# A change to a kernel

A Trainium2 kernel in raw Bass. Each change is traced through the code before it is run; then its result is given, and at the end why.

## The inputs

From the reference program:

~~~python
D_MODEL = 1024
BATCH = 1
SEQ = 512
DEPTH = 1
D_MIX = D_MODEL
HEAD_DIM = 64
D_ATTN = D_MIX // 2
N_HEADS = D_ATTN // HEAD_DIM
D_CONV = D_MIX - D_ATTN
D_IN = 3 * D_ATTN + 2 * D_CONV
CONV_WIDTH = 31
DILATED_BRANCHES = ((128, 1), (512, 4), (2048, 16))
ATTN_BLOCK = 128
N_GROUPS = 4
EXPERTS_PER_GROUP = 8
N_EXPERTS = N_GROUPS * EXPERTS_PER_GROUP
TOP_K_INNER = 2
D_EXPERT = D_MODEL // 2
MOE_BLOCK = 256
NORM_EPS = 1e-6
N_MOD = 6
CHUNK = 64
Q_BLOCK = 128
N_META = 16
SB_HEADS = 8
SB_HEAD_DIM = 64
GLA_HEADS = 4
GLA_HEAD_DK = 128
GLA_HEAD_DV = 256
GATE_RANK = 16
GATE_TAU = 16.0
D_FF = 2816
CONV_W = 3
N_BRANCHES = 2
EPS = 1e-6
SB_WIDTH = SB_HEADS * SB_HEAD_DIM
GLA_K_WIDTH = GLA_HEADS * GLA_HEAD_DK
GLA_V_WIDTH = GLA_HEADS * GLA_HEAD_DV
IN_WIDTHS = (SB_WIDTH, SB_WIDTH, SB_WIDTH, GLA_K_WIDTH, GLA_K_WIDTH, GLA_V_WIDTH, GLA_V_WIDTH, GATE_RANK, N_BRANCHES * D_MODEL)
_drawn_inputs = setup_inputs
def setup_inputs(seed=0):
    out = dict(first_inputs(seed))
    for name, value in second_inputs(seed + 1).items():
        if name != "x":
            out[name + "_2"] = value
    return out
def setup_inputs(seed=0):
    import zlib
    import numpy as np
    out = dict(_drawn_inputs(seed))
    spreads = {}
    factors = {'b_mod': 2.709,
     'g_norm1': 5.246,
     'conv_b': 8.0,
     'conv_ln_g': 7.401,
     'conv_ln_b': 7.242,
     'g_norm2': 3.135,
     'b_router_group': 8.0,
     'b_router_expert': 7.546,
     'gla_head_norm_2': 4.907,
     'norm_mix_post_2': 3.483,
     'norm_ffn_pre_2': 3.2,
     'conv_b_2': 5.098,
     'norm_ffn_post_2': 4.93}
    for name, (base, spread) in spreads.items():
        noise = np.random.default_rng([zlib.crc32(name.encode()), seed]).standard_normal(out[name].shape)
        drawn = base * np.exp(spread * noise) if base else spread * noise
        out[name] = __import__('jax').numpy.asarray(drawn.astype(out[name].dtype))
    for name, factor in factors.items():
        out[name] = (out[name] * factor).astype(out[name].dtype)
    return out
~~~

## The kernel

This version passes the check below. Parts that the changes do not touch are left out, as marked.

~~~python
import math
from contextlib import ExitStack
import concourse.bass as bass
from concourse import mybir
ALU = mybir.AluOpType
ACT = mybir.ActivationFunctionType
F32 = mybir.dt.float32
I32 = mybir.dt.int32
F32R = mybir.dt.float32r
U32 = mybir.dt.uint32
AX_X = mybir.AxisListType.X
P = 128
D = 1024
KT = D // P
SEQ = 512
TT = SEQ // P
META = 16
L2 = SEQ + META
# ... lines 19 to 48 left out
def columns_chunk(w, c0, width=512):
    def make(slot):
        dst = slot[:, 0:KT * width].rearrange("p (k n) -> p k n", k=KT)
        return dst, w[:, c0:c0 + width].rearrange("(k p) n -> p k n", p=P)
    return make
def build_program(nc, a, out):
    ctx = ExitStack()
    with ctx:
        fixed = 24070
        fixed_mem = ctx.enter_context(nc.sbuf_tensor("fixed", [P, fixed], F32))
        psum = ctx.enter_context(nc.psum_tensor("psum", [P, 8, 512], F32))
# ... lines 60 to 71 left out
        before = region(P)
# ... lines 73 to 102 left out
        with nc.sbuf_tensor("first_block_memory", [P, 14576], F32) as arena:
            g["arena"] = arena
            with nc.sbuf_tensor("token_parts1", [P, 2, KT, SEQ], F32R) as hTP:
# ... lines 106 to 117 left out
        parts.weights = parts_memory[:, tokens2:].rearrange("p (s i n) -> p s i n", s=W_SLOTS, i=2)
        parts.spare = [flat[:, o:o + PIECE2] for o in (4224, 5248, 6272, 7296, 0, 1024, 2048, 3072)]
# ... lines 120 to 131 left out
        g["xP"] = ctx.enter_context(nc.sbuf_tensor("mix_parts", [P, 2, KT, L2], F32R))[:, :, :, :]
# ... lines 133 to 164 left out
class Mods:
# ... lines 166 to 183 left out
    def use(self, eng, c):
        eng.wait_ge(self.arrived[c % MOD_SLOTS], 16 * ((c - 4) // MOD_SLOTS + 1))
        return self.slots[c % MOD_SLOTS].rearrange("p (k n) -> p k n", k=KT)
# ... lines 187 to 194 left out
UW = SHIFTS * TAP_STEPS + SEQ
# ... lines 196 to 205 left out
def input_projection(g):
    nc, a, psum, arena = g["nc"], g["a"], g["psum"], g["arena"]
    mods, parts, small, hTP, res = g["mods"], g["parts1"], g["small"], g["hTP"], g["res"]
# ... lines 209 to 220 left out
    ti, tj = (arena[:, o + i:o + i + SEQ].bitcast(I32) for i in (384, 896))
    tf = arena[:, o + 1408:o + 1408 + SEQ]
# ... lines 223 to 239 left out
    IDLE_BANK, TURN_BANK, COLS_BANK, MOD_BANK, C_BANK = 0, 1, 2, 3, 4
    with ExitStack() as cx:
# ... lines 242 to 250 left out
        ready, taken = sem("projection_in_psum"), sem("projection_taken")
# ... lines 252 to 255 left out
        def _(pool):
# ... lines 257 to 264 left out
            pool.iota(ti, [[-1, SEQ]], base=SEQ - P, channel_multiplier=1).then_inc(iota_ok, 1)
# ... lines 266 to 275 left out
            pool.memset(uT[:, :, TAPS - 1 + SEQ:], 0.0).then_inc(zeroed, 1)
        @block.tensor
        def _(pe):
# ... lines 279 to 298 left out
            for k in range(4, KT):
                mod(k)
                idle_products(g, pe, IDLE_BANK, 1)
# ... lines 302 to 306 left out
            idle_products(g, pe, IDLE_BANK, 2)
            w = [parts.use(pe, n) for n in range(2)]
# ... lines 309 to 319 left out
            for n in range(2, 16):
                w = parts.use(pe, n)
# ... lines 322 to 328 left out
            for j in range(4):
                w = parts.use(pe, IV_AT + j)
# ... lines 331 to 337 left out
        def _(act):
# ... lines 339 to 345 left out
            def take(n):
                act.wait_ge(ready, n + 1)
                src, m = psum[:, n % 4 if n < 16 else 4 + n % 4, :], n % 4
                if n < 4:
                    act.activation(uT[:, m, TAPS - 1:TAPS - 1 + SEQ], src, ACT.Copy).then_inc(taken, 1)
                elif n < 8:
                    act.activation(y[:, m, :], src, ACT.Sigmoid).then_inc(taken, 1)
                elif n < 12:
                    act.activation(qT[:, m, :], src, ACT.Copy, scale=HD ** -0.5).then_inc(taken, 1)
                elif n < 16:
# ... lines 356 to 404 left out
        def _(dve):
# ... lines 406 to 410 left out
            def mod_steps(count):
                for n in range(mod_at[0], min(mod_at[0] + count, 8 * KT)):
                    c, k = 4 + n // KT, n % KT
                    w = mods.use(dve, c)
# ... lines 415 to 419 left out
            def gate(m):
                u = uT[:, m, TAPS - 1:TAPS - 1 + SEQ]
# ... lines 422 to 503 left out
def idle_products(g, pe, bank, count):
    for _ in range(count):
        pe.matmul(g["psum"][:, bank, :], g["ident"], g["constants"], start=True, stop=True)
# ... lines 507 to 515 left out
def attention_and_conv(g):
    nc, a, psum, arena = g["nc"], g["a"], g["psum"], g["arena"]
# ... lines 518 to 534 left out
    S_BANK, T_BANK, O_BANK, L_BANK, C_BANK, M_BANK = 0, 2, 4, 5, 6, 7
# ... lines 536 to 538 left out
    with ExitStack() as cx:
# ... lines 540 to 550 left out
        def _(pe):
# ... lines 552 to 560 left out
            def turn(s):
                i = s % TT
                for r in range(2):
# ... lines 564 to 566 left out
                    for j in range(i + 1):
                        last = pe.transpose(psum[:, T_BANK + r, j * P:(j + 1) * P], sc[:, s % 3, r, j * P:(j + 1) * P], ident)
# ... lines 569 to 577 left out
                            w = v[:, j, h * HD:(h + 1) * HD] if bank == O_BANK else ones[:, 0:HD]
                            last = pe.matmul(psum[HD * r:HD * r + HD, bank, j * P:], w, PT[pair % 2][:, r, j, j * P:],
                                             start=(j == 0), stop=(j == TT - 1))
                last.then_inc(o_ps, 1)
            def conv(n):
                m, step = divmod(n, TAP_STEPS)
                if step == 0:
                    pe.wait_ge(dg, m + 1)
                    pe.wait_ge(shift_in[shift_buffer(m)], 16 * SHIFTS * GROUPS_IN * (2 if m == 3 else 1))
                    if m >= 2:
                        pe.wait_ge(y_done, m - 1)
                for c in range(GROUPS_IN):
                    last = pe.matmul(psum[GROUP * c:GROUP * c + GROUP, C_BANK + m % 2, :], diag[:, m % 2, GROUPS_IN * step + c, :],
                                     shifted[shift_buffer(m)][:, c, SHIFTS * step:SHIFTS * step + SEQ],
                                     start=(step == 0), stop=(step == TAP_STEPS - 1))
                if step == TAP_STEPS - 1:
                    last.then_inc(c_ps, 1)
            def mean():
                pe.wait_ge(y_done, CM)
                for m in range(CM):
                    last = pe.matmul(psum[:, C_BANK, :], ones, y[:, m, :], start=(m == 0), stop=(m == CM - 1))
                last.then_inc(mean_ps, 1)
            def spread():
                for m in range(CM):
                    pe.wait_ge(sq, m + 1)
                    last = pe.matmul(psum[:, M_BANK, :], ones, squares[:, m, :], start=(m == 0), stop=(m == CM - 1))
                last.then_inc(var_ps, 1)
            def mod_rows(i):
                if i == 0:
                    pe.wait_ge(s_sb, 2 * STEPS)
                if i >= 2:
                    pe.wait_ge(rows_sb, i - 1)
# ... lines 610 to 615 stand in the diff
                for n in range(CONV_BY[s], CONV_BY[s + 1]):
                    conv(n)
                if s + 1 < STEPS:
                    scores(s + 1)
                if s >= 3 and (s - 3) % TT == TT - 1:
                    values((s - 3) // TT)
                if s == CONV_END + 1:
                    mean()
                if s == CONV_END + 3:
                    spread()
                if s >= STEPS:
                    mod_rows(2 * (s - STEPS))
# ... lines 628 to 633 stand in the diff
        @block.scalar
        def _(act):
            def exps(s):
                n = (s % TT + 1) * P
                for r in range(2):
                    u = 2 * s + r
                    act.wait_ge(mx, u + 1)
                    act.activation(sc[:, s % 3, r, 0:n], sc[:, s % 3, r, 0:n], ACT.Exp, bias=nmax[:, u:u + 1]).then_inc(e_ok, 1)
            def take_probs(s):
                pair, i = divmod(s, TT)
                if pair >= 2 and i == 0:
                    act.wait_ge(o_ps, pair - 1)
                for r in range(2):
                    act.wait_ge(pt_ps, 2 * s + r + 1)
                    act.activation(PT[pair % 2][:, r, 0:i + 1, i * P:(i + 1) * P],
                                   psum[:, T_BANK + r, 0:(i + 1) * P].rearrange("p (j n) -> p j n", j=i + 1), ACT.Copy).then_inc(pt_sb, 1)
            def take_conv(m):
                act.wait_ge(c_ps, m + 1)
                act.activation(y[:, m, :], psum[:, C_BANK + m % 2, :], ACT.Identity, bias=col(g, "conv_b")[:, m:m + 1]).then_inc(y_done, 1)
            def mod_rows(i):
                row, half = divmod(i, 2)
                out, src = modacc[:, 2048 + 512 * i:2560 + 512 * i], psum[:, S_BANK + half, :]
                if row in (1, 2):
                    act.wait_ge(rows_ps, 2 * row + 2)
                    out = modacc[:, 2048 + D * row:2048 + D * row + D].rearrange("p (k n) -> p n k", k=KT)[:, 64 * half:64 * half + 64, :]
                    src = src.rearrange("p (n k) -> p n k", k=KT)
                else:
                    act.wait_ge(rows_ps, i + 1)
                act.activation(out, src, ACT.Copy).then_inc(rows_sb, 1)
            for s in range(STEPS + 2):
                if s >= 2:
                    take_probs(s - 2)
# ... lines 666 to 683 left out
        def _(dve):
# ... lines 685 to 694 left out
            def scores(s):
                pair, i = divmod(s, TT)
                n = (i + 1) * P
                off = SEQ - n
# ... lines 699 to 746 left out
def output_and_routing(g, sem, dma_sem):
    nc, a, psum, late, dram = g["nc"], g["a"], g["psum"], g["late"], g["dram"]
# ... lines 749 to 799 left out
    ready, taken = sem("mix_in_psum"), sem("mix_taken")
# ... lines 801 to 832 left out
    def route_pe(pe):
# ... lines 834 to 839 left out
                if t:
                    pe.wait_ge(t_sb, 2 * t + half - 1)
                for k in range(4):
                    last = pe.transpose(psum[:, 4 + half, k * P:(k + 1) * P],
                                        h2[:, t, (4 * half + k) * P:(4 * half + k + 1) * P], ident)
                last.then_inc(t_ps, 1)
        def route(t):
            if t == 0:
                pe.wait_ge(loads, 16 * 5)
                pe.wait_ge(wr_ok, 2)
            for k in range(KT):
                if k in (0, 4):
                    pe.wait_ge(t_sb, 2 * t + 1 + k // 4)
                last = pe.matmul(psum[:, 6, t * RL:(t + 1) * RL], h2T[:, k, t * P:(t + 1) * P], wr[:, k, :],
                                 start=(k == 0), stop=(k == KT - 1))
            last.then_inc(r_ps, 1)
        def mixed(k):
            return mixA[:, k, :] if k < 4 else y[:, k - 4, :]
        def mix(i, ks):
            t, n = divmod(i, 2)
            for k in ks:
                last = pe.matmul(psum[:, i % 4, :], mixed(k)[:, t * P:(t + 1) * P], w[n][:, k, :],
                                 start=(k == 0), stop=(k == KT - 1))
            return last
        for i in range(4):
            mix(i, range(4))
        pe.wait_ge(conv_out, CM)
        for i in range(2 * TT):
            t, n = divmod(i, 2)
            if i >= 4:
                pe.wait_ge(taken, i - 3)
                mix(i, range(4))
# ... lines 872 to 877 stand in the diff
        turn(TT - 1)
        route(TT - 1)
        pe.wait_ge(both_ok, 1)
        rows = lambda x: x.rearrange("p t n -> p (t n)")
        pe.matmul(psum[:, 7, 0:P], g["before"], rows(both), start=True, stop=False)
        pe.matmul(psum[:, 7, 0:P], ones, rows(earlier), start=False, stop=True)
        pe.matmul(psum[:, 7, P:P + EXPERTS], ones, both[:, TT - 1, :], start=True, stop=False)
        pe.matmul(psum[:, 7, P:P + EXPERTS], ones, earlier[:, TT - 1, :], start=False, stop=True).then_inc(rank_ps, 1)
        idle_products(g, pe, 0, 2)
    def last_route_pe(pe):
        pe.wait_ge(column_ok, 1)
        pe.matmul(psum[0:1, 6, 0:MORE], expert_col, ident[:, 0:MORE], start=True, stop=True).then_inc(row_ps, 1)
    def route_act(act):
        act.wait_ge(vr, 1)
        act.activation(deviation, variance, ACT.Sqrt).then_inc(rt, 1)
        for m in range(CM):
            act.wait_ge(z_ok, m + 1)
            act.activation(y[:, m, :], y[:, m, :], ACT.Silu, bias=col(g, "conv_ln_b")[:, m:m + 1],
                           scale=col(g, "conv_ln_g")[:, m:m + 1]).then_inc(conv_out, 1)
        act.wait_ge(eps_ok, 1)
        for t in range(TT):
            act.wait_ge(x1, 2 * t + 2)
            act.activation(squares, res[:, t, :], ACT.Square, accum_out=ss[:, t:t + 1]).then_inc(ssq, 1)
            act.wait_ge(ssq, t + 1)
            act.activation(rstd[:, t:t + 1], ss[:, t:t + 1], ACT.Sqrt, bias=eps_col, scale=1.0 / D).then_inc(root, 1)
            for half in range(2):
                act.wait_ge(t_ps, 2 * t + half + 1)
                act.activation(h2T[:, 4 * half:4 * half + 4, t * P:(t + 1) * P],
                               psum[:, 4 + half, :].rearrange("p (k n) -> p k n", k=4), ACT.Copy).then_inc(t_sb, 1)
            act.activation(h2P[:, 0, t, :], h2[:, t, :], ACT.Copy).then_inc(h2_high, 1)
        act.wait_ge(neg_ok, 1)
        for t in range(TT):
# ... lines 910 to 1096 left out
def experts(g):
    nc, psum, dram, late, arena = g["nc"], g["psum"], g["dram"], g["late"], g["arena"]
# ... lines 1099 to 1125 left out
    with ExitStack() as cx:
# ... lines 1127 to 1204 left out
        def _(pe):
# ... lines 1206 to 1269 left out
            def select_first():
                def part_of_tile(u, part, t, bank, lo):
                    for i in range(2):
                        last = pe.matmul(psum[:, bank, lo:lo + BC], h2P[:, i, t, (2 * u + part) * P:(2 * u + part + 1) * P], pick[:, t, :],
# ... lines 1274 to 1433 left out
class Parts:
# ... lines 1435 to 1467 left out
        parts = [self.slot(p, part).rearrange("p (k n) -> p k n", k=k) for part in range(2)]
        return lambda part: parts[part]
    def use(self, pe, p):
        pe.wait_ge(self.low_ok, p + 1)
        return self.by_part(p)
# ... lines 1473 to 1479 left out
        c, _, _, before, _ = self.pieces[p]
        act.wait_ge(self.arrived[c % RAW_SLOTS], 16 * (c // RAW_SLOTS + 1))
        if before in self.done:
# ... lines 1483 to 1486 left out
    def low(self, dve, p):
        if p >= len(self.pieces):
            return
        dve.wait_ge(self.high_ok, p + 1)
        raw, high = self.views(p, 0)
        _, out = self.views(p, 1)
        dve.tensor_tensor(out, raw, high.bitcast(F32), ALU.subtract).then_inc(self.low_ok, 1)
    def new_phase(self):
        self.done, self.raw_done = {}, {}
def columns(w, c0, width=256):
    def make(slot):
        dst = slot[:, 0:KT * width].rearrange("p (k n) -> p k n", k=KT)
        return dst, w[:, c0:c0 + width].rearrange("(k p) n -> p k n", p=P)
    return make
def block_of_rows(w, r0, k, c0, width):
    def make(slot):
        dst = slot[:, 0:k * width].rearrange("p (k n) -> p k n", k=k)
        return dst, w[r0:r0 + k * P, c0:c0 + width].rearrange("(k p) n -> p k n", p=P)
    return make
def later_weights(g):
# ... lines 1507 to 1511 left out
        for cut, k, where, before in cuts:
# ... lines 1513 to 1515 left out
    def cut_of(k0, k, width):
        return lambda raw: raw[:, k0 * width:(k0 + k) * width].rearrange("p (k n) -> p k n", k=k)
# ... lines 1518 to 1553 left out
    assert len(pieces) == UP_AT
    for j in range(FM // 2):
# ... lines 1556 to 1558 left out
        for i in range(2):
            for c in (up, gate):
                n = len(pieces)
                before = n - 4 if n >= UP_AT + 4 else WO_AT + 2 + n - UP_AT
# ... lines 1563 to 1568 left out
MGLA_AT, MSB_AT, GOUT_AT, SBO_AT, WO_AT, UP_AT = 37, 45, 53, 61, 65, 73
DOWN_AT = UP_AT + 2 * FM
# ... lines 1571 to 1574 left out
def turned(pe, out, w, x, lo, width, k_tiles=KT, m0=0):
    for k in range(k_tiles):
        last = three(pe, out, lambda part: w(part)[:, k, m0:m0 + P], lambda part: x(part)[:, k, lo:lo + width],
                     k == 0, k == k_tiles - 1)
    return last
LEAD_GROUP = 32
def lead_rows(pe, g, out, p):
    parts, lead = g["parts"], g["lead"]
    parts.use(pe, p + 1)
# ... lines 1584 to 1597 left out
def combine(g, sem, dma_sem):
    a, psum, rows_memory, dram = g["a"], g["psum"], g["rows_memory"], g["dram"]
    res, meta, ident, small = g["res"], g["meta"], g["ident"], g["small"]
    parts, hnP, lead = g["parts"], g["hnP"], g["lead"]
# ... lines 1602 to 1617 left out
    BANKS = (0, 6, 4, 0, 2)
# ... lines 1619 to 1643 left out
    def place(part, i, half):
        n, c = (P, META + (i - 1) * P) if i else (META, 0)
        return (hnP[:, part, 4 * half:4 * half + 4, c:c + n],
                psum[:, BANKS[i] + half, :].rearrange("p (k n) -> p k n", k=4)[:, :, 0:n])
# ... lines 1648 to 1654 left out
    def finish_dve(dve):
        step = Steps(dve, dstep)
        def add(t):
            dve.wait_ge(mixed_ps, t + 1)
            for half in range(2):
                c = slice(512 * half, 512 * half + 512)
                last = dve.tensor_tensor(res[:, t, c], res[:, t, c], psum[:, BANKS[t + 1] + half, :], ALU.add)
# ... lines 1662 to 1737 left out
            if t < TT:
                first_half(t)
            if t >= 1:
                take(t)
            if t < TT:
                second_half(act, t)
    def finish_pe(pe, n):
        def project(m):
            w = parts.use(pe, Q_AT + m)
            turned(pe, psum[:, 4 + m, 0:HALF], w, lambda part: hnP[:, part], 0, HALF)
        def mix(t):
            bank = BANKS[t + 1]
            pe.wait_ge(y_in[t], 32)
            for k in range(2):
                for half in range(2):
                    pe.matmul(psum[:, bank + half, :], g["weight_diag"][:, 2 * t + k, :], y[:, 2 * t + k, 512 * half:512 * half + 512],
                              start=(k == 0), stop=False)
            if t == 0:
                pe.wait_ge(g["own_sb"], 1)
                pe.wait_ge(g["y_sb"], n + FIRST_MORE)
            for half in range(2):
                rows = slice(BR * half, BR * half + BR)
                last = pe.matmul(psum[:, bank + half, :], g["own_rows"][rows, t * P:(t + 1) * P], g["own_y"][rows, :],
                                 start=False, stop=True)
            last.then_inc(mixed_ps, 1)
        def turn(i):
            n = P if i else META
            src = hn[0:n, i % 2, :] if i else meta[0:n, :]
            pe.wait_ge(hn_ok, i + 1)
            for half in range(2):
                for k in range(4):
                    last = pe.transpose(psum[:, BANKS[i] + half, k * P:k * P + n],
# ... lines 1770 to 1781 stand in the diff
        pe.wait_ge(hn_low, 6)
        project(0)
        turn(3)
        project(1)
        turn(4)
        project(2)
        project(3)
    return prepare_sync, finish_sync, gather, gather_more, finish_pe, prepare_act, finish_act, mix_more, finish_dve
HISTORY = 2
UP_PARTS = ((META - HISTORY, 256 + HISTORY), (META + 256, 256))
Z_AT = {3: 0, 2: 128, 1: 384, 0: 768}
Z_META = 1280
Z_ALL = Z_META + L2
K_ROWS, LATER_KEYS = META + 2 * P, META + 2 * P
def stick_breaking(g):
    nc, a, psum, arena, big = g["nc"], g["a"], g["psum"], g["arena"], g["big"]
    parts, hnP, ones, upto, future = g["parts"], g["hnP"], g["ones"], g["upto"], g["future"]
    sbuf = big[:, 0:2 * Z_ALL].rearrange("p (i n) -> p i n", i=2)
    g["sbT"] = sbT = big[:, 8 * L2:12 * L2].rearrange("p (m n) -> p m n", m=4)
    g["gq"] = gq = big[:, 7656:7656 + 4 * L2].rearrange("p (h n) -> p h n", h=GH)
    q2 = arena[:, 0:8 * L2].rearrange("p (h n) -> p h n", h=HEADS)
    o = 8 * L2
    v = arena[:, o:o + 2560].rearrange("p (t n) -> p t n", t=TT + 1)
    o += 2560
    tail = arena[:, o:o + Z_ALL]
    o += Z_ALL
    zbuf = arena[:, o:o + 3 * Z_ALL].rearrange("p (i n) -> p i n", i=3)
    o += 3 * Z_ALL
    k2 = [src[:, at:at + K_ROWS] for src, at in [(big, 6336 + K_ROWS * n) for n in range(4)] +
          [(big, 2 * Z_ALL), (big, 2 * Z_ALL + K_ROWS), (big, 9768), (arena, o)]]
    x = lambda part: hnP[:, part]
    BANKS = [4, 5, 6, 7, 0, 1, 2, 3]
# ... lines 1814 to 1820 left out
    with ExitStack() as cx:
        sem, dma_sem = g["semaphores"](cx)
        ready, taken, zeroed = sem("sb_projection_in_psum"), sem("sb_projection_taken"), sem("sb_pads_set")
# ... lines 1824 to 1834 left out
        def _(pe):
            for n in range(EARLY):
                pe.nop().then_inc(ready, 1)
            def project(n):
                first, m, i = outputs[n]
                w = parts.use(pe, first + m)
                if n >= 8:
                    pe.wait_ge(taken, n - 7)
                lo, width = columns_of(first, i)
                turned(pe, psum[:, BANKS[n % 8], 0:width], w, x, lo, width).then_inc(ready, 1)
                if i == 1:
                    parts.read_by(first + m, ready, n + 1)
            def project_rows(r):
# ... lines 1848 to 1860 left out
                for j in range(2):
                    w = parts.use(pe, V_AT + 2 * c + j)
# ... lines 1863 to 1871 left out
            def linear_query(h):
                w = parts.use(pe, GQ_AT + h // 2)
# ... lines 1874 to 1876 left out
                turned(pe, psum[:, 6, META:META + HALF], w, x, (h % 2) * HALF, HALF).then_inc(q_ps, 1)
                if h % 2:
                    parts.read_by(GQ_AT + h // 2, q_ps, h + 1)
            def scores(h):
                for n, (i, r, bank, at) in enumerate(PIECES):
# ... lines 1882 to 1886 left out
                    elif i == "x":
                        out, k, q = psum[:, bank, :], k2[h][row, 0:P], q2[row, h, META:]
                    else:
                        t = int(i)
                        lo, first = META + t * P, (0, P, META, META + P)[t]
                        out, k, q = psum[:, bank, at:at + L2 - lo], k2[h][row, first:first + P], q2[row, h, lo:]
                    pe.matmul(out, k, q, start=True, stop=True).then_inc(z_ps, 1)
            def rest(h):
                s = sbuf[:, h % 2, :]
                pe.wait_ge(sp_ok, h + 1)
                for n, i in enumerate(RESTS):
# ... lines 1898 to 1902 left out
                    elif i == "x":
# ... lines 1904 to 1949 left out
        def _(act):
            def take_projection(n):
                first, m, half = outputs[n]
                act.wait_ge(ready, n + 1)
                bank = psum[:, BANKS[n % 8], :]
                lo, width = columns_of(first, half)
                for r in range(2):
                    src, h = bank[HD * r:HD * r + HD, :], 2 * m + r
                    if first == Q_AT:
                        for d in range(2):
                            last = act.activation(q2[HD * d:HD * d + HD, h, lo:lo + width], src[:, 0:width], ACT.Copy, scale=HD ** -0.5)
                    elif half == 0:
# ... lines 1962 to 1993 left out
            def take(h):
                lo = 64 * (h % 2)
                act.wait_ge(pv_ps, 3 * h + 2)
                act.activation(sbT[lo:lo + 64, h // 2, META:], psum[0:HD, 5, :], ACT.Copy).then_inc(pv_sb, 1)
                act.wait_ge(pv_ps, 3 * h + 3)
                act.wait_ge(q_ps, h + 1)
                act.activation(sbT[lo:lo + 64, h // 2, 0:META], psum[0:HD, 6, 0:META], ACT.Copy).then_inc(pv_sb, 1)
# ... lines 2001 to 2024 left out
        def _(dve):
# ... lines 2026 to 2028 left out
            def take_scores(h, n):
# ... lines 2030 to 2036 left out
                elif i == "x":
# ... lines 2038 to 2045 left out
            def add_other_keys(h):
                lo = 64 * (h % 2)
                dve.wait_ge(pv_ps, 3 * h + 2)
                dve.wait_ge(pv_sb, 3 * h + 1)
                out = sbT[lo:lo + 64, h // 2, META:]
# ... lines 2051 to 2061 left out
            def exponent(h, n):
# ... lines 2063 to 2065 left out
                if i == "m":
                    rows, lo, w = META, Z_META, META
                elif i == "x":
                    rows, lo, w = META, Z_META + META, 512
                else:
                    rows, lo, w = P, Z_AT[i], (TT - i) * P
                dve.tensor_tensor(s[0:rows, lo:lo + w], z[0:rows, lo:lo + w], psum[0:rows, bank, 0:w], ALU.subtract).then_inc(arg_ok, 1)
# ... lines 2073 to 2086 left out
            for h in range(HEADS):
# ... lines 2088 to 2098 left out
                elif h % 2 == 0:
# ... lines 2100 to 2105 left out
def gated_linear(g):
    nc, a, psum, arena, big, small = g["nc"], g["a"], g["psum"], g["arena"], g["big"], g["small"]
    parts, hnP, ones, ident = g["parts"], g["hnP"], g["ones"], g["ident"]
# ... lines 2109 to 2141 left out
    BANKS = [0, 1, 2]
# ... lines 2143 to 2159 left out
    with ExitStack() as cx:
        sem, dma_sem = g["semaphores"](cx)
        ready, taken, small_in = sem("gla_projection_in_psum"), sem("gla_projection_taken"), dma_sem("gate_weights_loaded")
# ... lines 2163 to 2185 left out
        def _(pe):
            def bank(n):
                if n >= len(BANKS):
                    pe.wait_ge(taken, n - len(BANKS) + 1)
                return psum[:, BANKS[n % len(BANKS)], :]
            w = parts.use(pe, LR_AT)
            for i in range(2):
                turned(pe, bank(LR + i)[:, 0:HALF], w, x, i * HALF, HALF).then_inc(ready, 1)
# ... lines 2194 to 2200 left out
            for h in range(GH):
                w = parts.use(pe, GK_AT + h)
                for i in range(2):
                    turned(pe, bank(GK + 2 * h + i)[:, 0:HALF], w, x, i * HALF, HALF).then_inc(ready, 1)
                parts.read_by(GK_AT + h, ready, GK + 2 * h + 2)
            pe.wait_ge(taken, 18)
            def level(n, l):
# ... lines 2208 to 2213 left out
                cut = lambda lo, n: slice(lo // share, (lo + n) // share)
# ... lines 2215 to 2222 left out
            def value_rows(r):
                c, t = row_outputs[r]
                if r >= len(BANKS) and row_outputs[r - len(BANKS)][1] == TT:
                    pe.wait_ge(lead_ok, row_outputs[r - len(BANKS)][0] + 1)
# ... lines 2227 to 2233 left out
                for j in range(2):
                    w = parts.use(pe, GV_AT + 2 * c + j)
# ... lines 2236 to 2261 left out
            for c, (c0, n) in enumerate(span):
# ... lines 2263 to 2278 left out
                w = parts.use(pe, GR_AT + c // 2)
                if c:
                    pe.wait_ge(gr_sb, c)
                lo, width = UP_PARTS[c % 2]
                turned(pe, psum[:, 7, 0:width], w, x, lo, width).then_inc(gr_ps, 1)
# ... lines 2284 to 2297 left out
        def _(act):
            step = Steps(act, astep)
            def take(n, dst, rows_, width, scale=1.0, func=ACT.Copy, bias=None):
                act.wait_ge(ready, n + 1)
                kw = {} if bias is None else {"bias": bias}
                act.activation(dst, psum[0:rows_, BANKS[n % 3], 0:width], func, scale=scale, **kw).then_inc(taken, 1)
# ... lines 2304 to 2357 left out
            for c, (c0, n) in enumerate(span):
# ... lines 2359 to 2376 left out
                width = UP_PARTS[c % 2][1]
                act.activation(gr[:, c, 0:width], psum[:, 7, 0:width], ACT.Copy).then_inc(gr_sb, 1)
# ... lines 2379 to 2382 left out
        def _(dve):
# ... lines 2384 to 2390 left out
                step(dve.scalar_tensor_tensor(out=masks[:, l, :], in0=xor, scalar=1.0, in1=g["before"], op0=ALU.is_equal,
                                              op1=ALU.mult))
# ... lines 2393 to 2434 left out
            def add_lead(c):
                n = ROWS + row_outputs.index((c, TT))
                dve.wait_ge(taken, n + 1)
                add_lead_rows(dve, step, v[0:META, TT, c * 256:(c + 1) * 256], psum[:, BANKS[n % 3], 0:256]).then_inc(lead_ok, 1)
# ... lines 2439 to 2504 left out
class PostNorm:
    def __init__(self, g, sem, small_at, meta_first=False):
        self.g, s, self.meta_first = g, g["small"], meta_first
        self.parts = s[:, small_at:small_at + 10].rearrange("p (t n) -> p t n", n=2)
        self.ss, self.rstd = s[:, small_at + 10:small_at + 15], s[:, small_at + 15:small_at + 20]
        self.sq, self.var, self.root, self.added = sem("row_squares"), sem("row_variance"), sem("row_root"), sem("rows_added")
# ... lines 2511 to 2516 left out
        for i, bank in enumerate(banks):
# ... lines 2518 to 2523 left out
    def dve(self, dve, step, t, banks, gain, tmp):
# ... lines 2525 to 2531 left out
        for i, bank in enumerate(banks):
            c = slice(512 * i, 512 * i + 512)
            step(dve.scalar_tensor_tensor(out=tmp[0:n, c], in0=self.g["psum"][0:n, bank, :], scalar=rstd, in1=gain[0:n, c],
                                          op0=ALU.mult, op1=ALU.mult))
        dve.tensor_tensor(rows, rows, tmp[0:n, 0:D], ALU.add).then_inc(self.added, 1)
FFN_BANKS = (2, 0, 3, 1, 4, 5)
WO_ORDER = [(j, n) for n in range(2) for j in range(4)]
WO_FIRST = [(0, 0), (1, 0), (2, 0), (0, 1), (3, 0), (1, 1), (2, 1), (3, 1)]
def mix_and_project(g):
    nc, a, psum, arena, big, small = g["nc"], g["a"], g["psum"], g["arena"], g["big"], g["small"]
    parts, hnP, xP, ident, sbT, oT = g["parts"], g["hnP"], g["xP"], g["ident"], g["sbT"], g["oT"]
# ... lines 2543 to 2552 left out
    BANKS = [0, 1, 2, 3]
    tokens, linear, stick = lambda i: hnP[:, i], lambda i: xP[:, i], lambda i: sbP[:, i]
# ... lines 2555 to 2557 left out
    bank = lambda n: psum[:, BANKS[n % 4], 0:UP_PARTS[n % 2][1]]
    gate_of = lambda n: tmp[:, n % 2, 0:UP_PARTS[n % 2][1]]
    with ExitStack() as cx:
        sem, dma_sem = g["semaphores"](cx)
        loads = dma_sem("mix_gain_loaded")
        ready, gate_ok, taken = sem("mixing_in_psum"), sem("gate_ready"), sem("mixing_taken")
# ... lines 2564 to 2570 left out
        post = PostNorm(g, sem, 360, meta_first=True)
# ... lines 2572 to 2580 left out
        def _(pe):
            def output(n, first, group, x, k_tiles=KT, tiles=1):
                m, i = divmod(n - group, 2)
                p = first + m // tiles
                w = parts.use(pe, p)
                before = n - len(BANKS)
                if before >= GOUT:
                    pe.wait_ge(taken, before - GOUT + 1)
                elif before >= EARLY:
                    pe.wait_ge(gate_ok, before + 1)
                turned(pe, bank(n), w, x, *UP_PARTS[i], k_tiles, (m % tiles) * P).then_inc(ready, 1)
                if i == 1 and m % tiles == tiles - 1:
                    parts.read_by(p, ready, produced(n))
            for n in range(EARLY, GLA):
                output(n, GR_AT, GR, tokens)
            for n in range(GLA, SBG):
                output(n, MGLA_AT, GLA, tokens)
            for n in range(SBG, GOUT):
                output(n, MSB_AT, SBG, tokens)
            pe.wait_ge(o_low, 16)
            for n in range(GOUT, SBO):
                output(n, GOUT_AT, GOUT, linear)
            pe.wait_ge(sb_low, 4)
            for n in range(SBO, END):
                output(n, SBO_AT, SBO, stick, 4, 2)
            pe.wait_ge(taken, END - GOUT)
            def turn(t):
                n = P if t else HISTORY
                pe.wait_ge(hn_ok, t + 1)
                for h in range(2):
                    if t >= 2:
                        pe.wait_ge(hn_low, 2 * (t - 2) + h + 1)
                    for k in range(4):
                        last = pe.transpose(psum[:, 4 + 2 * (t % 2) + h, k * P:k * P + n],
                                            hn[0:n, t % 2, (4 * h + k) * P:(4 * h + k + 1) * P], ident[0:n, 0:n])
                    last.then_inc(hn_ps, 1)
            for t in range(TT + 1):
                if t >= 2:
                    pe.wait_ge(post.added, t - 1)
                cols = token_columns(t - 1) if t else slice(META - HISTORY, META - HISTORY + P)
                for j, n in WO_FIRST if t == 0 else WO_ORDER:
                    if t == 0:
                        pe.wait_ge(m_low, 4 * j + 4)
                    w = parts.use(pe, WO_AT + 4 * n + j)
                    for k in range(2):
                        last = three(pe, psum[:, WB[t % 2][n], :], lambda i: xP[:, i, 2 * j + k, cols],
                                     lambda i: w(i)[:, k, :], j + k == 0, j == 3 and k == 1)
                    if j == 3:
                        last.then_inc(wo_ps, 1)
                if t >= 2:
                    turn(t - 2)
            for p in range(WO_AT, UP_AT):
                parts.read_by(p, wo_ps, 9 + (p - WO_AT) // 4)
            turn(TT - 1)
            pe.wait_ge(hn_low, 6)
            pe.wait_ge(post.added, TT)
            lo, width = UP_PARTS[0]
# ... lines 2638 to 2643 stand in the diff
                if n >= EARLY:
                    act.wait_ge(ready, produced(n))
                act.activation(dst, g["gr"][:, n, 0:UP_PARTS[n % 2][1]] if n < EARLY else bank(n), func).then_inc(gate_ok, 1)
            def high_output(n):
                act.wait_ge(gated, n + 1)
                act.activation(half(xP[:, 0], n), half(oT, n), ACT.Copy).then_inc(o_high, 1)
            for n in range(16):
                if n >= 2:
                    act.wait_ge(gated, n - 1)
                gate(GR + n, gate_of(n), ACT.Silu)
                if n:
                    high_output(n - 1)
                if n % 2 and n > EARLY - 1:
                    parts.high(act, GR_AT + n // 2 + W_SLOTS)
            high_output(15)
            for n in range(16):
                gate(GLA + n, half(sg_gla, n), ACT.Sigmoid)
                if n % 2:
                    parts.high(act, MGLA_AT + n // 2 + W_SLOTS)
            act.wait_ge(o_low, 16)
            for n in range(16):
                gate(SBG + n, half(sg_sb, n), ACT.Sigmoid)
                if n % 2:
                    parts.high(act, MSB_AT + n // 2 + W_SLOTS)
            for k in range(4):
                act.activation(sbP[:, 0, k, :], sbT[:, k, :], ACT.Copy).then_inc(sb_high, 1)
            for m in range(8):
                parts.high(act, GOUT_AT + m + W_SLOTS)
            parts.high(act, WO_AT)
            parts.high(act, WO_AT + 1)
            for n in range(16):
                act.wait_ge(mixed, n + 1)
                act.activation(half(xP[:, 0], n), half(sg_gla, n), ACT.Copy).then_inc(m_high, 1)
# ... lines 2677 to 2681 left out
            def second_half(t):
                rows, n = post.rows(t)
                act.wait_ge(post.added, t + 1)
                act.wait_ge(post.sq, 2 * t + 2)
# ... lines 2686 to 2695 left out
            for t in range(TT + 2):
                if t <= TT:
# ... lines 2698 to 2700 left out
                    post.act(act, t, WB[t % 2], squares)
                    if t == TT:
                        parts.high(act, UP_AT + 2)
                        parts.high(act, UP_AT + 3)
                    second_half(t)
                if t == TT - 1:
                    parts.high(act, UP_AT)
                    parts.high(act, UP_AT + 1)
# ... lines 2709 to 2711 left out
        def _(dve):
# ... lines 2713 to 2740 left out
                dve.tensor_tensor(half(xP[:, 1], n), half(sg_gla, n), half(xP[:, 0], n).bitcast(F32), ALU.subtract).then_inc(m_low, 1)
            for n in range(16):
                dve.wait_ge(gate_ok, SBG + n + 1)
                dve.wait_ge(ready, produced(SBO + n))
                dve.tensor_tensor(half(sg_sb, n), half(sg_sb, n), bank(SBO + n), ALU.mult).then_inc(taken, 1)
                dve.wait_ge(taken, 16 + n + 1)
                dve.tensor_tensor(half(sg_gla, n), half(sg_gla, n), half(sg_sb, n), ALU.add).then_inc(mixed, 1)
                if n:
                    low_mix(n - 1)
                if n % 4 == 0 and n:
                    parts.low(dve, WO_AT + 1 + n // 4)
            low_mix(15)
            parts.low(dve, WO_AT + 5)
            parts.low(dve, WO_AT + 6)
            parts.low(dve, WO_AT + 7)
            dve.wait_ge(loads, 48)
            def rows_out(t):
                rows, n = post.rows(t)
                dve.wait_ge(sq2, t + 1)
                dve.tensor_scalar(ss[0:n, t:t + 1], ss[0:n, t:t + 1], 1.0 / D, EPS, ALU.mult, ALU.add).then_inc(var2, 1)
                dve.wait_ge(root2, t + 1)
                step(dve.reciprocal(rstd[0:n, t:t + 1], rstd[0:n, t:t + 1]))
                if t >= 2:
                    dve.wait_ge(hn_ps, 2 * (t - 1))
                dve.scalar_tensor_tensor(out=hn[0:n, t % 2, :], in0=rows, scalar=rstd[0:n, t:t + 1], in1=gpre[0:n, :],
                                         op0=ALU.mult, op1=ALU.mult).then_inc(hn_ok, 1)
            def low_rows(t):
                for h in range(2):
                    dve.wait_ge(hn_high, 2 * t + h + 1)
                    out, src = place(1, t, h)
                    high, _ = place(0, t, h)
                    dve.tensor_tensor(out, src, high.bitcast(F32), ALU.subtract).then_inc(hn_low, 1)
# ... lines 2773 to 2778 stand in the diff
                    parts.low(dve, UP_AT + 1)
                if t:
                    low_rows(t - 1)
            low_rows(TT)
        @block.sync
        def _(sp):
            sp.dma_start(gain, a["norm_mix_post_2"].to_broadcast([P, D])).then_inc(loads, 16)
            sp.dma_start(gpre, a["norm_ffn_pre_2"].to_broadcast([P, D])).then_inc(loads, 16)
            sp.dma_start(g["meta"][0:HISTORY, :], a["meta_tokens_2"][META - HISTORY:, :]).then_inc(loads, 16)
            parts.load_until(sp, 40)
    parts.new_phase()
def feed_forward(g):
    nc, a, psum, arena, big, small = g["nc"], g["a"], g["psum"], g["arena"], g["big"], g["small"]
    parts, xP, res = g["parts"], g["xP"], g["res"]
    IN_BIG = 20
    products = [big[:, 512 * m:512 * m + 512] for m in range(IN_BIG)]
    products += [g["gt2"][:, 512 * m:512 * m + 512] for m in range(FM - IN_BIG)]
    AHEAD = 8
    prodP = g["hnP"].rearrange("p i k n -> p (i k n)")[:, 0:AHEAD * 2 * SEQ].rearrange("p (s i n) -> p s i n", s=AHEAD, i=2)
    gain, part, squares = (arena[:, o:o + D] for o in (0, D, 2 * D))
    y = arena[:, 3 * D:4 * D].rearrange("p (i n) -> p i n", i=2)
    UP = SEQ + 2
    up = arena[:, 4 * D:4 * D + 2 * UP].rearrange("p (i n) -> p i n", i=2)
    tokens = lambda i: xP[:, i]
    BANKS = FFN_BANKS
    convw = lambda j, m: g["convw2"][:, j * FM + m:j * FM + m + 1]
    with ExitStack() as cx:
        sem, dma_sem = g["semaphores"](cx)
        loads, stored = dma_sem("ffn_gain_loaded"), dma_sem("output_stored")
        ready, taken, dstep = sem("ffn_in_psum"), sem("ffn_taken"), sem("ffn_dve_step")
        conv_ok, act_ok, prod_ok = sem("ffn_conv_ready"), sem("gelu_ready"), sem("product_ready")
        prod_high, prod_low = sem("product_high_parts"), sem("product_low_parts")
        down_read, acc = sem("down_pieces_read"), sem("down_in_psum")
        post = PostNorm(g, sem, 420)
        block = cx.enter_context(nc.Block())
        @block.tensor
        def _(pe):
            def bank(n):
                if n >= 6:
                    if n % 3 < 2:
                        pe.wait_ge(taken, 2 * ((n - 6) // 3) + n % 3 + 1)
                    else:
                        pe.wait_ge(prod_ok, (n - 6) // 3 + 1)
                return psum[:, BANKS[n % 6], :]
            for m in range(FM):
# ... lines 2824 to 2830 stand in the diff
                parts.read_by(UP_AT + 2 * m, ready, 3 * m + 2)
                w = parts.use(pe, UP_AT + 2 * m + 1)
                c = slice(256 if m == 0 else 0, SEQ)
                turned(pe, bank(3 * m + 2)[:, c], w, tokens, META + c.start, SEQ - c.start).then_inc(ready, 1)
                parts.read_by(UP_AT + 2 * m + 1, ready, 3 * m + 3)
            pe.wait_ge(prod_ok, FM)
            def down(m, t):
                w = parts.by_part(DOWN_AT + m)
                for i in range(2):
                    last = three(pe, psum[:, 2 * t + i, :], lambda part: prodP[:, m % AHEAD, part, t * P:(t + 1) * P],
                                 lambda part: w(part)[:, 0, 512 * i:512 * i + 512], m == 0, m == FM - 1)
                return last
            for m in range(FM - 2):
                pe.wait_ge(prod_low, m + 1)
                parts.use(pe, DOWN_AT + m)
                for t in range(TT):
                    last = down(m, t)
                last.then_inc(down_read, 1)
                parts.read_by(DOWN_AT + m, down_read, m + 1)
            pe.wait_ge(prod_low, FM)
            parts.use(pe, DOWN_AT + FM - 1)
            for t in range(TT):
                down(FM - 2, t)
                down(FM - 1, t).then_inc(acc, 1)
        def high_product(act, m):
            if m < FM:
                act.wait_ge(prod_ok, m + 1)
                if m >= AHEAD:
                    act.wait_ge(down_read, m - AHEAD + 1)
                act.activation(prodP[:, m % AHEAD, 0, :], products[m], ACT.Copy).then_inc(prod_high, 1)
        def low_product(dve, m):
            if m < FM:
                dve.wait_ge(prod_high, m + 1)
                dve.tensor_tensor(prodP[:, m % AHEAD, 1, :], products[m], prodP[:, m % AHEAD, 0, :].bitcast(F32),
                                  ALU.subtract).then_inc(prod_low, 1)
        @block.scalar
        def _(act):
            for m in range(FM):
                if m >= 2:
                    act.wait_ge(conv_ok, m - 1)
                at = 0
                for i, (_, width) in enumerate(UP_PARTS):
                    act.wait_ge(ready, 3 * m + i + 1)
                    act.activation(up[:, m % 2, at:at + width], psum[:, BANKS[(3 * m + i) % 6], 0:width], ACT.Copy).then_inc(taken, 1)
                    at += width
                if m:
                    parts.high(act, UP_AT + 2 * m + 3)
                parts.high(act, UP_AT + 2 * m + 4)
                if m:
                    act.wait_ge(conv_ok, m)
                    act.activation(y[:, (m - 1) % 2, :], y[:, (m - 1) % 2, :], ACT.Gelu_apprx_tanh).then_inc(act_ok, 1)
                if 2 <= m < AHEAD + 2:
                    high_product(act, m - 2)
            act.wait_ge(conv_ok, FM)
            act.activation(y[:, (FM - 1) % 2, :], y[:, (FM - 1) % 2, :], ACT.Gelu_apprx_tanh).then_inc(act_ok, 1)
            parts.high(act, UP_AT + 2 * FM + 3)
            for m in range(FM - W_SLOTS):
                parts.high(act, DOWN_AT + W_SLOTS + m)
                high_product(act, AHEAD + m)
            for t in range(TT):
                act.wait_ge(acc, t + 1)
                post.act(act, t, (2 * t, 2 * t + 1), squares)
        @block.vector
        def _(dve):
            step = Steps(dve, dstep)
            def conv(m):
                dve.wait_ge(taken, 2 * m + 2)
                src, dst = up[:, m % 2, :], y[:, m % 2, :]
                if m >= 2:
                    dve.wait_ge(prod_ok, m - 1)
                step(dve.tensor_scalar(dst, src[:, 0:SEQ], convw(0, m), col(g, "conv_b_2")[:, m:m + 1], ALU.mult, ALU.add))
                step(dve.scalar_tensor_tensor(out=dst, in0=src[:, 1:SEQ + 1], scalar=convw(1, m), in1=dst, op0=ALU.mult, op1=ALU.add))
                dve.scalar_tensor_tensor(out=dst, in0=src[:, 2:SEQ + 2], scalar=convw(2, m), in1=dst, op0=ALU.mult,
                                         op1=ALU.add).then_inc(conv_ok, 1)
            def product(m):
# ... lines 2906 to 2912 stand in the diff
                if m:
                    product(m - 1)
                    parts.low(dve, UP_AT + 2 * m + 3)
                parts.low(dve, UP_AT + 2 * m + 4)
                if 2 <= m < AHEAD + 2:
                    low_product(dve, m - 2)
            product(FM - 1)
            parts.low(dve, UP_AT + 2 * FM + 3)
            for m in range(FM - W_SLOTS):
                parts.low(dve, DOWN_AT + W_SLOTS + m)
                low_product(dve, AHEAD + m)
            dve.wait_ge(loads, 16)
            for t in range(TT):
                if t:
                    dve.wait_ge(post.added, t)
                post.dve(dve, step, t, (2 * t, 2 * t + 1), gain, part)
        @block.sync
        def _(sp):
            sp.dma_start(gain, a["norm_ffn_post_2"].to_broadcast([P, D])).then_inc(loads, 16)
            parts.load_until(sp, len(parts.chunks))
            for t in range(TT):
                sp.wait_ge(post.added, t + 1)
                sp.dma_start(g["out"][0, t * P:(t + 1) * P, :], res[:, t, :]).then_inc(stored, 16)
            sp.wait_ge(stored, 16 * TT)
    parts.new_phase()
_INS = ["x", "c", "w_mod", "b_mod", "g_norm1", "w_in", "conv_w", "conv_b", "conv_ln_g", "conv_ln_b", "w_out", "g_norm2",
        "w_router_group", "b_router_group", "w_router_expert", "b_router_expert", "w_exp_gate", "w_exp_up", "w_exp_down",
        "g_final", "meta_tokens_2", "norm_mix_pre_2", "w_in_2", "w_gk_up_2", "b_gk_2", "gla_head_norm_2", "w_sb_out_2",
        "w_gla_out_2", "w_o_2", "norm_mix_post_2", "norm_ffn_pre_2", "w_ffn_up_2", "w_ffn_gate_2", "conv_w_2", "conv_b_2",
        "w_ffn_down_2", "norm_ffn_post_2"]
def kernel(**inputs):
    import numpy as _np
# ... lines 2945 to 2953 left out
    out = nc.dram_tensor("out_0_dram", (1, SEQ, D), _mybir.dt.float32, kind="ExternalOutput").ap()
# ... lines 2955 to 2957 left out
~~~

## The check

Each version is built for the chip and then run in the instruction-level simulator with its race detector on. The run must end, and the outputs must be finite and agree with the reference within bounds. A version can fail by a data race, a semaphore race, a deadlock, NaN or inf, wrong values, a read of memory that it has not written, or a refusal by the build. The simulator fills memory that was never written with NaN and refuses most reads of bytes that still belong to an earlier tile. The race detector takes semaphore waits and drains, with what follows from them, as order. Queue order serves between TensorE's matmuls and transposes, except in the row-tile case below; on another engine it does not order a compute instruction's write after an earlier compute instruction's read, whatever the distance. It also counts as data races, when nothing orders them, two engines on one PSUM bank and 32-partition quadrant, reads included; two matmuls from different row tiles of one tiling mode into one bank and quadrant; and two Pool instructions in which different Q7 cores both read or both write the same 16 partitions, the cores being counted from each operand's start partition. A wait on an engine's compute instruction covers its earlier compute instructions. Most reads of SBUF or PSUM bytes last written under another tensor's name are refused, padding included.

## Change 1, to the kernel above

~~~diff
--- before.py
+++ after.py
@@ -610,6 +610,7 @@
                 pe.matmul(psum[:, S_BANK + i % 2, :], ones, modacc[:, 2048 + 512 * i:2560 + 512 * i], start=True,
                           stop=True).then_inc(rows_ps, 1)
             scores(0)
+            idle_products(g, pe, M_BANK, 2)
             for s in range(STEPS + 2):
                 if s >= 2:
                     turn(s - 2)
@@ -628,6 +629,7 @@
                     mod_rows(2 * (s - STEPS) + 1)
             mod_rows(4)
             mod_rows(5)
+            idle_products(g, pe, T_BANK, 1)
             values(PAIRS - 1)
             mod_rows(6)
             mod_rows(7)
@@ -872,6 +874,8 @@
             if t and n:
                 route(t - 1)
             mix(i, range(4, KT)).then_inc(ready, 1)
+            if i == 2:
+                idle_products(g, pe, 6, 2)
             if t and n == 0:
                 turn(t - 1)
         idle_products(g, pe, 0, 4)
@@ -1770,12 +1774,14 @@
                                         src[:, (4 * half + k) * P:(4 * half + k + 1) * P], ident[0:n, 0:n])
                 last.then_inc(hn_ps, 1)
         pe.wait_ge(g["diag_ok"], 1)
+        idle_products(g, pe, BANKS[4], 4)
         mix(0)
         turn(0)
         mix(1)
         pe.wait_ge(hn_low, 2)
         pe.wait_ge(lead_sb, 2)
         mix(2)
+        idle_products(g, pe, BANKS[4], 2)
         turn(1)
         mix(3)
         turn(2)
@@ -2638,6 +2644,8 @@
             turned(pe, psum[:, FFN_BANKS[0], 0:width], parts.use(pe, UP_AT), linear, lo, width)
             turned(pe, psum[:, FFN_BANKS[2], 0:256], parts.use(pe, UP_AT + 1), linear, META, 256)
             turn(TT)
+            pe.wait_ge(post.added, TT + 1)
+            turned(pe, psum[:, FFN_BANKS[3], 0:width], parts.use(pe, UP_AT + 2), linear, lo, width)
         @block.scalar
         def _(act):
             def gate(n, dst, func):
@@ -2773,6 +2781,8 @@
             for t in range(TT + 1):
                 post.dve(dve, step, t, WB[t % 2], gain, part)
                 dve.wait_ge(post.added, t + 1)
+                if t == TT:
+                    parts.low(dve, UP_AT + 2)
                 rows_out(t)
                 if t == TT - 1:
                     parts.low(dve, UP_AT)
@@ -2824,7 +2834,7 @@
                 w = parts.use(pe, UP_AT + 2 * m)
                 for i, (lo, width) in enumerate(UP_PARTS):
                     n = 3 * m + i
-                    if n == 0:
+                    if n in (0, 3):
                         pe.nop().then_inc(ready, 1)
                     else:
                         turned(pe, bank(n)[:, 0:width], w, tokens, lo, width).then_inc(ready, 1)
@@ -2906,7 +2916,6 @@
                 dve.wait_ge(act_ok, m + 1)
                 dve.wait_ge(ready, 3 * m + 3)
                 dve.tensor_tensor(products[m], y[:, m % 2, :], psum[:, BANKS[(3 * m + 2) % 6], :], ALU.mult).then_inc(prod_ok, 1)
-            parts.low(dve, UP_AT + 2)
             parts.low(dve, UP_AT + 3)
             for m in range(FM):
                 conv(m)
~~~

### Trace

1. The hunks in order.
 - Attention, PE: two idle products into `M_BANK` (7) after `scores(0)`.
 - Attention, PE: one idle product into `T_BANK` (2) after `mod_rows(5)`, before `values(PAIRS - 1)`.
 - Routing, PE: two idle products into bank 6 at `i == 2`.
 - Combine, PE: four idle products into `BANKS[4]` (2) after `diag_ok`, and two more after `mix(2)`.
 - Mix and project, PE: a wait `post.added >= TT + 1`, then a product of piece `UP_AT + 2` into `FFN_BANKS[3]` (bank 1).
 - Mix and project, DVE: `parts.low(dve, UP_AT + 2)` at `t == TT`.
 - Feed forward, PE: `n == 3` becomes a nop that increments `ready`.
 - Feed forward, DVE: the opening `parts.low(dve, UP_AT + 2)` goes.

2. Idle operands. `idle_products` multiplies `g["ident"]` by `g["constants"]` into a whole bank with `start=True, stop=True`. The output is 512 fp32, exactly one bank, and the operands use the full array, so no second row tile appears here. The same call stands in `input_projection` and in `route_pe`. Where `constants` lives is left out, so whether its bytes survive to `combine` cannot be read from the print.

3. Bank 7 in attention. Does anything hold live data there after `scores(0)`? The printed writer is `spread`, which runs at `s == CONV_END + 3` and starts with `start=(m == 0)`. Scores use banks from 0, turns use 2 and 3, values 4 and 5, conv 6 and 7 through `C_BANK + m % 2`. The conv use matters: bank 7 also receives odd conv columns, m = 1 and 3. `conv` is first called inside the loop, after the idle products, and m = 1 begins with `start=(step == 0)`. PE queue order serves between TensorE writes, and the idle products precede any conv result that ACT takes. `conv` puts four column groups into the bank, but different column tiles are not different row tiles. Closed.

4. Bank 2 in attention. Can ACT still read it in `take_probs(STEPS - 1)`? The last `turn` is `turn(STEPS - 1)` at `s = STEPS + 1`. PE then runs `mod_rows(2)`, `(3)`, `(4)`, `(5)`. Each has `pe.wait_ge(rows_sb, i - 1)`, so `mod_rows(5)` needs `rows_sb >= 4`, which ACT's `mod_rows(3)` supplies.
 ACT's loop opens with `take_probs(s - 2)`, and at `s = STEPS + 1` that is the last one. ACT's own row calls are left out. If they mirror PE's, two per trip from `s = STEPS`, then rows 2 and 3 follow `take_probs(STEPS - 1)`, and the wait on the fourth row covers it. ACT's row 2 also waits `rows_ps >= 4`, met by PE's `mod_rows(3)`, itself after the last turn. Nothing printed contradicts this order. `values` uses banks 4 and 5, so nothing needed is overwritten.

5. Bank 6 in routing. `route(t - 1)` runs under `if t and n`: first at i = 3 (t = 1, n = 1). The idle products come at i = 2, before any logits, so they wipe none. Is attention's mean, also in bank 6, still being read? PE passed `pe.wait_ge(conv_out, CM)` before the loop. `conv_out` follows `z_ok` for each column, and the centred columns come after the mean was consumed. `route(0)` restarts its columns at `k == 0`; turns use banks 4 and 5, mixes 0 to 3. Closed.

6. Bank 2 in combine. `BANKS = (0, 6, 4, 0, 2)`. `mix(0)` writes 6 and 7, `turn(0)` 0 and 1, `mix(1)` 4 and 5, `mix(2)` 0 and 1, `turn(1)` 6 and 7, `mix(3)` 2 and 3. The first idle group thus precedes every printed use of bank 2, and the second group also precedes `mix(3)`, whose `k == 0` product starts afresh. No partial sum is lost.
 The open point is a late evacuation of bank 2 by the expert code: only `diag_ok` is waited for, while `y_sb` is waited for inside `mix(0)`. Which banks the last expert rows use is left out. It remains a residual risk.

7. Bank 1 at the end of mix and project. `post.added >= TT` already precedes the products into banks 2 and 3. `WB` itself is left out, but those waits fit tile 3 in 2 and 3 and tile 4 in 0 and 1. The new wait for `TT + 1` = 5 covers all five tiles, so whichever of the four banks tile 4 used is free after DVE's last `added`. `turn(TT)` writes 4 and 5. ACT's squares of tile 4 precede DVE's add through the norm chain. Closed.
 Operand columns: `UP_PARTS[0]` is (14, 258), columns 14 to 271: history and tiles 1 and 2. `hn_low >= 6` is two increments for each of t = 0, 1, 2. Covered.

8. Does piece `UP_AT + 2` arrive without a cycle? ACT at `t == TT` calls `parts.high(act, UP_AT + 2)` before `second_half(TT)`. Its `before` is WO_AT + 4, registered as `wo_ps >= 9 + 1` = 10; PE gives two per tile, 10 after t = 4, before `turn(TT)`. DVE then meets `high_ok`, runs the low part and goes on to `rows_out(TT)`, which feeds `hn_ok` 5 for `turn(TT)`. No arrow turns back. Order of low parts: UP_AT and UP_AT + 1 at `t == TT - 1`, +2 at TT, +3 at the start of feed forward, so `low_ok` still counts pieces in order and the removed call is made exactly once.

9. Feed forward, n = 3. ACT at m = 1, i = 0 waits `ready >= 4` and reads `psum[:, BANKS[3], 0:258]`: bank 1, the width stored. The increment still comes, so later counts (`3 * m + 2`, `3 * m + 3`) stand. `bank(3)` had no wait to lose; bank 1 is next written at n = 9, which waits `taken >= 3`, the increment of ACT's read of n = 3. Closed on banks.

10. Is the nop itself safe? The n = 0 nop precedes all products; this one follows n = 1 and n = 2. The Trainium skill's PSUM page says a nop is a sequencer instruction whose increment can fire while a matmul is in flight. On silicon `ready` could be 2 with n = 1 unfinished, and ACT's `wait_ge(ready, 2)` could pass early. `parts.use(pe, UP_AT + 2)` waits on `low_ok`, already met, so it drains nothing.
 The check's own terms differ: queue order serves between TensorE's matmuls and transposes, and a wait on an engine's compute instruction covers its earlier compute instructions. In that order the increments are nop, n = 1, n = 2, nop, and each value has one source. This is the weakest place; if the detector treats the nop as unordered, a semaphore race follows.

11. Weighing. Counts, banks, operand columns and slot reuse agree. The riskiest addition is the mid-stream nop on `ready`, ordered under the stated check by TensorE queue order; after it comes bank 2 in `combine`, whose earlier readers are left out. The forecast is a pass, with a semaphore race as the likeliest alternative.

Verdict before the run: it passes the check (chance of passing: 60 in 100).

### Result

The version failed with a semaphore race.

~~~text
SemaphoreRace: PE (I-14447) increments semaphore 226:ffn_in_psum from 3 to 4 and is not ordered after Activation (I-16613)'s wait for it >= 2, which can be met by PE (I-14420) (incremented it to 2) and also by this update: on hardware the wait may pass after either.
~~~

## Trying a fix

Step 10 found it: PE I-14447 is the `n == 3` nop, raising `ffn_in_psum` from 3 to 4; I-14420 is the `n == 1` product, which Activation I-16613 counts with `ready >= 2`. The nop has to follow the products' completions; `ready >= 3` on PE supplies that.

~~~diff
--- before.py
+++ after.py
@@ -2836,4 +2836,6 @@
                     n = 3 * m + i
                     if n in (0, 3):
+                        if n:
+                            pe.wait_ge(ready, n)
                         pe.nop().then_inc(ready, 1)
                     else:
~~~

Before the nop only the first nop and the products n = 1 and n = 2 raise `ready`, so 3 needs all of them. The nop then follows every increment that Activation's wait for 2 and DVE's wait for 3 count. Those products need nothing from later PE work, so no cycle arises, and no count changes. The remaining risk is a fault hidden until now. Chance of passing: 88 in 100.

The patched version passed the check.

The run bears out the cause and the forecast; it was not run on a chip. The patch cures the fault: the second nop can no longer supply a count that belongs to a product. It gives up an overlap, since PE holds back n = 4 until n = 2 has completed. The other hunks, bank 2 in `combine` among them, passed with the whole and were not tested alone.

## Why change 1 failed

The PSUM page of the Trainium skill decides it: a nop's increment waits only for the dispatch of earlier engine instructions, not for their completion. The nop at n = 0 was safe because it is the first increment of `ready`: no product counted there was in flight before it.

A chip could be harmed: by that page ACT may read bank 0 before its product is finished, or collide with TensorE there.

The trace in hindsight. Step 10 found the exact place, the page and the wait, and named a semaphore race as the alternative, yet it rested its forecast of a pass on a false sentence: "In that order the increments are nop, n = 1, n = 2, nop, and each value has one source." It assumed that the TensorE queue order which the check grants also orders a sequencer's semaphore increment. The page it had just cited denies this, and step 10 itself noted that `parts.use(pe, UP_AT + 2)` "drains nothing". "A wait on an engine's compute instruction covers its earlier compute instructions" did not help either, because the wait can be met by the nop, a sequencer instruction whose increment does not wait for the products to complete. Step 11 repeats the assumption where it calls the nop "ordered under the stated check by TensorE queue order".

Step 9 is right about the later counts, but it leaves out the earlier ones, 2 and 3, which the nop could now supply in place of a product. The residual risk of step 6, bank 2 in `combine`, is in the patched version too, and the check passed there.

To carry over. When an engine instruction, such as a TensorE product, is replaced by a nop that keeps a semaphore count, check whether earlier instructions counted on that semaphore can still be in flight. The nop may then meet the waits that count them, so order the nop after those increments, as by a wait for their full count, or after the waits themselves.
